# A change to a kernel

A Trainium2 kernel in Tile. Each change is traced through the code before it is run; then its result is given, and at the end why.

## The inputs

From the reference program:

~~~python
D_MODEL = 1024
BATCH = 1
SEQ = 512
DEPTH = 2
HEAD_DIM = 64
HGRN_WIDTH = D_MODEL // 4
HGRN_HEADS = HGRN_WIDTH // HEAD_DIM
HGRN_CHUNK = 64
FOURIER_WIDTH = D_MODEL // 4
FOURIER_GROUPS = FOURIER_WIDTH // HEAD_DIM
ATTN_WIDTH = D_MODEL // 2
ATTN_HEADS = ATTN_WIDTH // HEAD_DIM
MIX_WIDTH = HGRN_WIDTH + FOURIER_WIDTH + ATTN_WIDTH
DILATED_PATTERNS = ((128, 1), (512, 4), (2048, 16))
ROPE_THETA = 10000.0
D_FF = 4 * D_MODEL
RMS_EPS = 1e-6
NEG_BIG = -1e30
IN_SPLITS = (HGRN_WIDTH, HGRN_WIDTH, HGRN_WIDTH, HGRN_WIDTH, HGRN_WIDTH, FOURIER_WIDTH, ATTN_WIDTH, ATTN_WIDTH, ATTN_WIDTH)
IN_WIDTH = sum(IN_SPLITS)
SPLIT_POINTS = [sum(IN_SPLITS[:i + 1]) for i in range(len(IN_SPLITS) - 1)]
kernel_name = "hybrid_hgrn2_fnet_dilated_attn_encoder"
_drawn_inputs = setup_inputs
def setup_inputs(seed: int = 0) -> dict:
    key = jax.random.key(seed)
    ks = jax.random.split(key, 10)
    f32 = jnp.float32
    x = jax.random.normal(ks[0], (BATCH, SEQ, D_MODEL), f32)
    positions = jnp.broadcast_to(jnp.arange(SEQ, dtype=jnp.int32)[None, :], (BATCH, SEQ))
    attn_norm_w = 1.0 + 0.02 * jax.random.normal(ks[1], (DEPTH, D_MODEL), f32)
    w_in = jax.random.normal(ks[2], (DEPTH, D_MODEL, IN_WIDTH), f32) * D_MODEL ** -0.5
    hgrn_lower_bounds = 0.5 * jax.random.normal(ks[3], (DEPTH, 2, HGRN_WIDTH), f32)
    w_out = jax.random.normal(ks[4], (DEPTH, MIX_WIDTH, D_MODEL), f32) * MIX_WIDTH ** -0.5
    mlp_norm_w = 1.0 + 0.02 * jax.random.normal(ks[5], (DEPTH, D_MODEL), f32)
    w_up = jax.random.normal(ks[6], (DEPTH, D_MODEL, D_FF), f32) * D_MODEL ** -0.5
    w_down = jax.random.normal(ks[7], (DEPTH, D_FF, D_MODEL), f32) * D_FF ** -0.5
    final_norm_w = 1.0 + 0.02 * jax.random.normal(ks[8], (D_MODEL,), f32)
    return {"x": x, "positions": positions, "attn_norm_w": attn_norm_w, "w_in": w_in,
            "hgrn_lower_bounds": hgrn_lower_bounds, "w_out": w_out, "mlp_norm_w": mlp_norm_w,
            "w_up": w_up, "w_down": w_down, "final_norm_w": final_norm_w}
def setup_inputs(seed=0):
    import zlib
    import numpy as np
    out = dict(_drawn_inputs(seed))
    spreads = {}
    factors = {'attn_norm_w': 3.82, 'hgrn_lower_bounds': 5.764, 'final_norm_w': 2.994}
    for name, (base, spread) in spreads.items():
        noise = np.random.default_rng([zlib.crc32(name.encode()), seed]).standard_normal(out[name].shape)
        drawn = base * np.exp(spread * noise) if base else spread * noise
        out[name] = __import__('jax').numpy.asarray(drawn.astype(out[name].dtype))
    for name, factor in factors.items():
        out[name] = (out[name] * factor).astype(out[name].dtype)
    return out
~~~

## The kernel

This version passes the check below. Parts that the changes do not touch are left out, as marked.

~~~python
import math
from contextlib import ExitStack
import numpy as np
import concourse.bacc as bacc
import concourse.bass as bass
import concourse.tile as tile
from concourse import mybir
from concourse.bass_utils import run_bass_kernel_spmd
F32 = mybir.dt.float32
FR = mybir.dt.float32r
I32 = mybir.dt.int32
U8 = mybir.dt.uint8
AF = mybir.ActivationFunctionType
OP = mybir.AluOpType
PSUM = bass.MemoryType.PSUM
DRAM = bass.MemoryType.DRAM
D = 1024
S = 512
DEPTH = 2
DFF = 4096
P = 128
KT = D // P
EPS = 1e-6
NEG = -1e30
MAGIC = 12582912.0
NLEV = 5
# ... lines 27 to 41 stand in the diff
    h = np.ldexp(np.rint(m * 4096.0), e - 12)
    l = (a - h).astype(np.float32).astype(np.float64)
    m, e = np.frexp(l)
    l = np.ldexp(np.rint(m * 4096.0), e - 12)
    return h.astype(np.float32), l.astype(np.float32)
def _constants():
    c = {}
    cf = np.zeros((P, 132), np.float32)
    cf[:, :128] = np.eye(P)
    cf[:, 128] = 1.0 / D
# ... lines 52 to 60 left out
    lnc = np.full((P, 896), NEG, np.float32)
    lnc[cnt > 0] = np.log(cnt[cnt > 0].astype(np.float64)).astype(np.float32)
    c["c_lnc"] = lnc
    sel = np.zeros((P, 4, P), np.float32)
    for ch in range(4):
        for f in range(32):
            sel[32 * ch + f, ch, f::32] = 1.0
    c["c_sel"] = sel
    m = np.zeros((P, NLEV, 32), np.float32)
    s = (np.arange(P) % 32)[:, None]
    t = np.arange(32)[None, :]
    for lv in range(NLEV):
# ... lines 73 to 82 left out
    tt = np.arange(S)
# ... lines 84 to 90 left out
def _inv2pi_parts():
# ... lines 92 to 94 left out
    for sh in (14, 12, 12, 12, 12):
# ... lines 96 to 99 left out
        out.append(float(q) * 2.0 ** (-tot))
    return out
class Trunk:
    def __init__(self, ctx, tc, t):
        self.tc, self.nc, self.t = tc, tc.nc, t
        pool = lambda name, bufs, **kw: ctx.enter_context(tc.tile_pool(name=name, bufs=bufs, **kw))
        self.cp = pool("cp", 1)
        self.ps = pool("ps", 1, space=PSUM)
        self.dr = pool("dr", 2, space=DRAM)
        self.clk = 0.0
        self.evt = {}
        self.wlist = self.weight_order()
        self.wnext = []
        self.fresh = []
        self.run()
    def mm(self, out, a, b, **kw):
# ... lines 116 to 122 stand in the diff
        self.clk += 0.107
        self.nc.tensor.transpose(out, a, ident)
    def weave(self, streams):
        live = [[g, 0.0] for g in streams]
        while live:
            while self.fresh:
                live.insert(0, [self.fresh.pop(), 0.0])
            times = [self.evt.get(w, 1e9) if isinstance(w, str) else w for _, w in live]
            i = next((i for i, w in enumerate(times) if w <= self.clk), None)
            if i is None:
                i = min(range(len(live)), key=lambda j: times[j])
                assert times[i] < 1e9, [w for _, w in live]
                self.clk = times[i]
            try:
                live[i][1] = next(live[i][0])
            except StopIteration:
                live.pop(i)
    def psum(self, tag, name):
        return self.ps.tile([P, 512], F32, tag=tag, name=name, bufs=PBUFS[tag])
    def buf(self, tag, shape, name, dt=F32):
        return self.cp.tile(shape, dt, tag=tag, name=name, bufs=BUFS[tag])
    def xk(self, k):
        return self.x[k // 2][:, k % 2, :]
    def setup(self):
        nc, cp, t = self.nc, self.cp, self.t
        self.one = cp.tile([P, 1], F32, name="one")
        nc.vector.memset(self.one, 1.0)
        self.preload(AF.Exp, self.one)
        self.nw = cp.tile([P, 2, DEPTH, KT], F32, name="nw")
# ... lines 152 to 157 left out
        for k in range(1, KT):
# ... lines 159 to 162 left out
    def preload(self, func, src):
        nc = self.nc
        self.nc.scalar.activation(self.buf("pre", [P, 1], f"pre{len(self.wlist)}_{func.name}"), src, func)
    def setup_mixers(self):
        nc, cp, t = self.nc, self.cp, self.t
        self.lnc = cp.tile([P, 896], F32, name="lnc")
        self.mask = cp.tile([P, NLEV, 32], U8, name="mask")
        pos_i = self.buf("tq", [P, P], "pos_i", I32)
        for c in range(4):
# ... lines 172 to 184 stand in the diff
        e = cp.tile([P, DEPTH, 4], F32, name="lbe")
        r = cp.tile([P, 4], F32, name="lbr")
        self.lb = cp.tile([P, DEPTH, 4], F32, name="lbv")
        self.oml = cp.tile([P, DEPTH, 4], F32, name="oml")
        nc.vector.tensor_tensor(m, lbp[:, 0], lbp[:, 1], op=OP.max)
        nc.vector.tensor_tensor(e, lbp, m[:, None, :].to_broadcast([P, DEPTH, 4]), op=OP.subtract)
        nc.scalar.activation(e, e, AF.Exp)
        nc.vector.tensor_tensor(r, e[:, 0], e[:, 1], op=OP.add)
        nc.vector.reciprocal(r, r)
        nc.vector.tensor_tensor(e, e, r[:, None, :].to_broadcast([P, DEPTH, 4]), op=OP.mult)
        nc.vector.tensor_tensor(self.lb[:, 0], e[:, 0], e[:, 0], op=OP.subtract)
        nc.vector.tensor_tensor(self.lb[:, 1], e[:, 0], e[:, 1], op=OP.add)
        nc.vector.tensor_tensor(self.lb[:, 1], self.lb[:, 1], e[:, 0], op=OP.subtract)
        nc.vector.tensor_scalar(self.oml, self.lb, -1.0, 1.0, op0=OP.mult, op1=OP.add)
# ... lines 199 to 208 stand in the diff
        a1 = a1.bitcast(F32)
        v.tensor_tensor(a2, ang, a1, op=OP.subtract)
        c = _inv2pi_parts()
        v.tensor_scalar(acc, a1, c[4], None, op0=OP.mult)
        for a, k in ((a2, 3), (a1, 3), (a2, 2)):
            v.scalar_tensor_tensor(acc, a, c[k], acc, op0=OP.mult, op1=OP.add)
        for a, k in ((a1, 2), (a2, 1), (a1, 1), (a2, 0), (a1, 0)):
            v.tensor_scalar(prod, a, c[k], None, op0=OP.mult)
# ... lines 217 to 223 stand in the diff
                v.tensor_scalar(prod, acc, off, None, op0=OP.add)
            else:
                v.tensor_copy(prod, acc)
            for _ in range(2):
                v.tensor_scalar(rnd, prod, MAGIC, MAGIC, op0=OP.add, op1=OP.subtract)
                v.tensor_tensor(prod, prod, rnd, op=OP.subtract)
            tr = trig[:, i, :]
            nc.scalar.activation(tr, prod, AF.Sin, scale=2.0 * math.pi)
        yield "rb00"
        for i in range(2):
            tr = trig[:, i, :]
            ps = self.psum("tr", f"rope_ps{i}")
            for ch in range(4):
                self.mm(ps[:, ch * P:(ch + 1) * P], sel[:, ch, :], tr, start=True, stop=True)
            nc.scalar.activation(rope[:, i, :], ps, AF.Copy)
        nc.scalar.dma_start(self.rope, rope)
        self.evt["rope"] = self.clk
    def weight_order(self):
        w, o = self.t, []
        for l in range(DEPTH):
            for i in (4, 0, 1, 5, 2, 3, 6, 7, 8, 9, 18, 19, 20, 21, 10, 11, 12, 13, 14, 15, 16, 17, 22, 23):
                o.append((w["w_in"][l, i], f"in{l}_{i}"))
            for i in range(2):
                o.append((i, f"fc{l}_{i}"))
            for m in range(KT):
                o.append((w["w_out"][l, m], f"wo{l}_{m}"))
            for hf in range(2):
# ... lines 251 to 261 left out
    def prefetch(self, after=(None,)):
# ... lines 263 to 309 left out
        v.tensor_scalar(m, ps, EPS, None, op0=OP.add)
# ... lines 311 to 339 left out
    def norm_stats(self, which, layer):
# ... lines 341 to 343 left out
        ps = self.psum("tr", f"nps{which}{layer}")
        for it in range(4):
# ... lines 346 to 352 left out
        for it in range(4):
# ... lines 354 to 356 left out
        nc.scalar.activation(rb, ps2, AF.Copy)
        self.rcol, self.rb = rcol, rb
        self.evt[f"rb{which}{layer}"] = self.clk
    def proj_T(self, name, by_tile=False, tag="mm"):
        h, l = self.weights(name)
        ps = self.psum(tag, f"mm_{name}")
        yield from self.mac3(ps, [(h[:, k * P:(k + 1) * P], l[:, k * P:(k + 1) * P], self.xh[:, k, :], self.xl[:, k, :])
                                  for k in range(KT)], True, True, by_tile)
        return ps
    def proj_tok(self, names, name, xh, xl, evac, tags=("mm", "mm")):
        n = len(tags)
        ps = [self.psum(tag, f"mt_{name}{i}") for i, tag in enumerate(tags)]
        reg = [ps[it * n // 4][:, (it * n % 4) // n * 256:(it * n % 4) // n * 256 + 256] for it in range(4)]
        end = len(names) - (2 if n == 4 else 1)
        for c in range(end + 1):
            hl = [self.weights(wn) for wn in (names[c:] if c == end else names[c:c + 1])]
            for it in range(4):
                ss = slice(it * P, (it + 1) * P)
                for i, (h, l) in enumerate(hl):
                    yield from self.mac3(reg[it],
                                         [(xh(4 * (c + i) + k)[:, ss], xl(4 * (c + i) + k)[:, ss], h[:, k * 256:(k + 1) * 256],
                                           l[:, k * 256:(k + 1) * 256]) for k in range(4)],
                                         c + i == 0 and (n == 4 or it % 2 == 0), c + i == len(names) - 1)
                if c == end and n == 4:
                    evac(it, reg[it])
        if n < 4:
            for it in range(4):
                evac(it, reg[it])
# ... lines 385 to 391 stand in the diff
        for j in range(2):
            zz.append((yield from self.proj_T(f"in{layer}_{2 * p + j}", False, tags[1 + j])))
        self.evt[f"zp{layer}{p}"] = self.clk
    def hgrn_gates(self, layer, p, zq, zz):
        nc = self.nc
        v = nc.vector
        yield f"rb0{layer}"
        yield f"zp{layer}{p}"
        with self.tc.high_priority(offset=HP):
            qn = self.buf("th", [P, S], f"hqn{layer}{p}")
# ... lines 402 to 416 stand in the diff
                v.tensor_tensor(zs, zz[j], self.rb, op=OP.mult)
                sp = self.buf("th", [P, S], f"hsp{layer}{h}")
                nc.scalar.activation(sp, zs, AF.Sigmoid)
                nc.scalar.activation(zs, zs, AF.Sigmoid, scale=-1.0)
                om = self.oml[:, layer, h:h + 1]
                v.tensor_scalar(k[:, j, :], zs, om, None, op0=OP.mult)
                nc.scalar.activation(f[:, j, :], sp, AF.Identity, scale=om, bias=self.lb[:, layer, h:h + 1])
                self.late = v.tensor_tensor(q[:, j, :], qq[:, j, :], f[:, j, :], op=OP.mult)
            self.hgrn_pad(0, k)
        self.hg = getattr(self, "hg", {})
        self.hg[p] = (q, k, f, qq)
        self.evt[f"hz{layer}{p}"] = self.clk + LH[0]
    def hgrn_pad(self, lv, k):
        for lo in (0, 64):
            half = lambda z: z[lo:lo + 64].rearrange("p j s -> p (j s)").rearrange("p (n e b) -> p n e b", e=2, b=1 << lv)[:, :, lo // 64, :]
# ... lines 432 to 439 stand in the diff
                                 lambda k: self.xh[:, k, :], lambda k: self.xl[:, k, :], ev)
        self.evt[f"hv{layer}"] = self.clk + 1.0
    def hgrn_gate(self, layer, p):
        nc = self.nc
        v = nc.vector
        zg = yield from self.proj_T(f"in{layer}_{8 + p}")
        gn = self.buf("th", [P, S], f"hgn{layer}{p}")
        v.tensor_tensor(gn, zg, self.rb, op=OP.mult)
        sg = self.buf("th", [P, S], f"hgs{layer}{p}")
        nc.scalar.activation(sg, gn, AF.Sigmoid)
        v.tensor_tensor(self.gs[:, p, :], gn, sg, op=OP.mult)
        self.evt[f"hg{layer}{p}"] = self.clk + 1.0
    def hgrn_levels(self, layer, p):
        nc = self.nc
        v, mm = nc.vector, self.mm
        yield f"hz{layer}{p}"
        q, k, f, qq = self.hg[p]
        tag = ("tr", "sc")[p]
        tot = f.rearrange("p j s -> p (j s)")
        tots = qq.rearrange("p j s -> p (j s)")
        toff = 0
        wt = self.buf("hw", [P, 2, 4, 32], f"hw{layer}{p}")
        def groups(ps, kk, qq):
            for j in range(2):
                for it in range(4):
                    for g in range(4):
                        c0 = it * P + g * 32
                        cc = j * 128 + it * 32
                        mm(ps[32 * g:32 * g + 32, cc:cc + 32], kk[:, j, c0:c0 + 32], qq[:, j, c0:c0 + 32],
                           start=True, stop=True, skip_group_check=True)
        ps = self.psum(tag, f"hd{layer}{p}")
# ... lines 471 to 473 left out
        at = f.rearrange("p j (a b) -> p j a b", b=P)
        hb = None
        blk = 1
        for lv in range(7):
# ... lines 478 to 489 left out
            else:
                for j in range(2):
                    for it in range(4):
                        c0, c1, c2 = it * P, it * P + 64, it * P + 128
                        mm(hb[j][0:64, c1:c2], k[0:64, j, c0:c1], q[0:64, j, c1:c2], start=True, stop=True, skip_group_check=True)
                        mm(hb[j][64:128, c0:c1], k[64:128, j, c1:c2], q[64:128, j, c0:c1], start=True, stop=True, skip_group_check=True)
                for j in range(2):
                    nc.scalar.activation(at[:, j].rearrange("p a b -> p (a b)"), hb[j], AF.Copy)
            nb = S // blk
            te = tot.rearrange("p (n e) -> p n e", e=2)
            if lv > 0:
                new = tots[:, toff:toff + 2 * nb]
                v.tensor_tensor(new, te[:, :, 0], te[:, :, 1], op=OP.mult)
# ... lines 503 to 505 left out
            with self.tc.high_priority(offset=HP):
                for z, odd, lo in ((k, 0, 0), (k, 1, 64), (q, 1, 0), (q, 0, 64)):
                    zv = z[lo:lo + 64].rearrange("p j s -> p (j s)").rearrange("p (n e b) -> p n e b", e=2, b=blk)
                    dst = zv[:, :, odd, :]
                    v.tensor_tensor(dst, dst, te[lo:lo + 64, :, 1 - odd, None].to_broadcast([64, nb, blk]), op=OP.mult)
                    if z is k and lo == 64 and lv + 1 < NLEV:
                        self.hgrn_pad(lv + 1, k)
            if lv < NLEV:
                v.copy_predicated(wt.rearrange("p a b c -> p (a b) c"), self.mask[:, lv, None, :].to_broadcast([P, 8, 32]),
                                  ps[:, 0:256].rearrange("p (a c) -> p a c", c=32))
            blk *= 2
            yield self.clk + LH[1]
        af = at.rearrange("p j a b -> p (j a) b")
        for g in range(4):
            gs = slice(32 * g, 32 * g + 32)
            v.tensor_copy(af[gs, :, gs], wt[gs].rearrange("p j a b -> p (j a) b"))
        te = tot.rearrange("p (n e) -> p n e", e=2)
# ... lines 523 to 529 stand in the diff
        for j in range(2):
            ps = self.psum(tag, f"hk{layer}{p}{j}")
            for a in range(4):
                self.tp(ps[:, a * P:(a + 1) * P], k[:, j, a * P:(a + 1) * P], self.ident)
            nc.scalar.activation(kt[:, j].rearrange("p a b -> p (a b)"), ps, AF.Copy)
        yield self.clk + LH[2]
        yield f"hv{layer}"
        ps = self.psum(("tr", "sc")[p], f"hs{layer}{p}")
        pss = ps.rearrange("p (j a c) -> p j a c", j=2, a=4)
        for j in range(2):
            h = 2 * p + j
            for a in range(3):
                for dr in range(2):
                    lo = 64 * dr
                    mm(pss[lo:lo + 64, j, a + dr, :], kt[:, j, a + dr, lo:lo + 64], self.hv[:, a + dr, 64 * h:64 * h + 64],
                       start=True, stop=True, skip_group_check=True)
        v.tensor_copy(st[0:64, :, 1, :], pss[0:64, :, 0, :])
        v.tensor_copy(st[64:128, :, 2, :], pss[64:128, :, 3, :])
        for j in range(2):
            for a in (1, 2):
                v.scalar_tensor_tensor(st[0:64, j, a + 1, :], st[0:64, j, a, :], new[0:64, j, a:a + 1], pss[0:64, j, a, :],
                                       op0=OP.mult, op1=OP.add)
                b = 3 - a
                v.scalar_tensor_tensor(st[64:128, j, b - 1, :], st[64:128, j, b, :], new[64:128, j, b:b + 1], pss[64:128, j, b, :],
                                       op0=OP.mult, op1=OP.add)
# ... lines 555 to 561 stand in the diff
                h = 2 * p + j
                mm(po[64 * j:64 * j + 64, ss], self.hv[:, it, 64 * h:64 * h + 64], at[:, j, it, :],
                   start=it == 0, stop=False, skip_group_check=True)
            for j in range(2):
                mm(po[64 * j:64 * j + 64, ss], st[:, j, it, :], q[:, j, ss], start=False, stop=it == 3, skip_group_check=True)
        sq = self.buf("ta", [P, S], f"hsq{layer}{p}")
        nc.scalar.activation(sq, po, AF.Square)
        yield self.clk + LH[4]
        pn = self.psum(("tr", "sc")[p], f"hn{layer}{p}")
        for it in range(4):
            mm(pn[:, 2 * it:2 * it + 2], sq[:, it * P:(it + 1) * P], self.misc[:, 129:131], start=True, stop=True)
        r = self.rsqrt_small(pn[:, 0:8], 8, f"h{layer}{p}")
        yield self.clk + LH[5]
        yield f"hg{layer}{p}"
        pb = self.psum(("tr", "sc")[p], f"hbc{layer}{p}")
        for it in range(4):
            for j in range(2):
                mm(pb[64 * j:64 * j + 64, it * P:(it + 1) * P], r[:, 2 * it + j:2 * it + j + 1].to_broadcast([P, 64]), self.ident,
                   start=True, stop=True, skip_group_check=True)
        rg = self.buf("ta", [P, S], f"hrg{layer}{p}")
        v.tensor_tensor(rg, self.gs[:, p, :], pb, op=OP.mult)
        og = self.buf("ta", [P, S], f"hog{layer}{p}")
        v.tensor_tensor(og, rg, po, op=OP.mult)
# ... lines 585 to 591 stand in the diff
        self.evt[f"mix{layer}{k}"] = self.clk + LM
    def rope_scale(self, layer):
        nc = self.nc
        self.rr = self.buf("rr", [P, 2, S], f"rr{layer}")
        nc.scalar.dma_start(self.rr, self.rope)
        for i in range(2):
            nc.gpsimd.tensor_tensor(self.rr[:, i, :], self.rr[:, i, :], self.rb, op=OP.mult)
    def attn_qk(self, layer, g, which):
# ... lines 600 to 748 stand in the diff
        v = nc.vector
        us = []
        d1 = self.buf("tq", [P, 2, 256], f"d1{layer}", FR)
# ... lines 752 to 758 stand in the diff
        yield self.clk + 1.5
        ab = []
        for it in range(4):
            ps = self.psum("mm", f"f1{layer}{it}")
            ss = slice(it * P, (it + 1) * P)
            for p in range(2):
# ... lines 765 to 803 stand in the diff
        self.fresh.append(self.norm_stats(0, layer))
        if layer == 0:
            self.setup_mixers()
        yield from self.hgrn_proj(layer, 0)
        yield from self.hgrn_proj(layer, 1)
        yield from self.hgrn_values(layer)
        yield from self.hgrn_gate(layer, 0)
        yield from self.hgrn_gate(layer, 1)
        yield from self.attn_values(layer, 0)
        yield from self.attn_values(layer, 1)
        if layer == 0:
            yield "rope"
        self.rope_scale(layer)
        yield from self.attn_proj(layer, 0)
        yield from self.attn_proj(layer, 1)
        yield from self.fourier(layer)
        yield from self.out_proj(layer)
        yield from self.mlp(layer)
    def out_mac(self, ps, h, l, ks):
        return self.mac3(ps, [(h[:, k * P:(k + 1) * P], l[:, k * P:(k + 1) * P], self.mix[k][:, 0, :], self.mix[k][:, 1, :])
                              for k in ks], 0 in ks, KT - 1 in ks)
    def out_proj(self, layer):
# ... lines 826 to 829 left out
        for m in range(KT):
            if m == 0:
                for i in range(2):
                    h, l = self.weights(f"wo{layer}_{i}", i == 0)
                    ps = self.psum("mm", f"mo{layer}{i}")
                    yield from self.out_mac(ps, h, l, (0, 1, 2, 3, 4, 5))
                    part.append((h, l, ps))
                for k in (6, 7):
                    yield f"mix{layer}{k}"
                    yield from self.out_mac(part[0][2], *part[0][:2], (k,))
                self.prefetch()
                ps = part[0][2]
            elif m == 1:
                h, l, ps = part[1]
                yield from self.out_mac(ps, h, l, (6, 7))
            else:
                h, l = self.weights(f"wo{layer}_{m}")
                ps = self.psum("mm", f"mo{layer}{m}")
                yield from self.out_mac(ps, h, l, range(KT))
            xo = self.buf("tq", [P, S], f"xo{layer}{m}")
            nc.sync.dma_start(xo, src[:, m, :])
            nc.vector.tensor_tensor(self.xk(m), xo, ps, op=OP.add)
    def mlp_act(self, layer, f, ps):
# ... lines 853 to 859 stand in the diff
        return a
    def mlp(self, layer):
        nc = self.nc
        last = layer == DEPTH - 1
# ... lines 864 to 876 stand in the diff
                    a.append(self.mlp_act(layer, half * 16 + len(a), ps.pop(0)))
            if last:
# ... lines 879 to 887 stand in the diff
                        cs = slice(q * 256, (q + 1) * 256)
                        d = self.xt[it][:, cs]
                        nc.vector.tensor_tensor(d, d, ps, op=OP.add)
                        if half == 1:
                            st = ss[it]
                            o = xo[it][:, cs]
                            nc.scalar.activation(o, d, AF.Square, accum_out=st[:, q:q + 1])
                            if q == 3:
                                with self.tc.high_priority(offset=HP):
                                    r = self.final_scale(it, st)
                            if q < 3:
                                nc.vector.tensor_tensor(o, d, fw[:, cs], op=OP.mult)
                            if 0 < q < 3:
                                nc.vector.tensor_tensor(st[:, q:q + 1], st[:, q:q + 1], st[:, q - 1:q], op=OP.add)
                            if q == 3:
                                nc.scalar.activation(xo[it][:, 0:512], xo[it][:, 0:512], AF.Copy, scale=r)
                                nc.sync.dma_start(self.t["out"][it * P:(it + 1) * P, 0:512], xo[it][:, 0:512])
# ... lines 905 to 916 stand in the diff
                                                  for k in range(8)], c == 0, c == 1)
                    nc.vector.tensor_tensor(self.xk(m), self.xk(m), ps, op=OP.add)
    def x_tok(self):
        nc = self.nc
        yield self.clk + 20.0
        for it in range(4):
            for hf in range(2):
                ps = self.psum("tr", f"xt{it}{hf}")
                for k in range(4):
                    self.tp(ps[:, k * P:(k + 1) * P], self.xk(4 * hf + k)[:, it * P:(it + 1) * P], self.ident)
                nc.vector.tensor_copy(self.xt[it][:, hf * 512:(hf + 1) * 512], ps)
                yield self.clk + 4.0
        self.evt["xtok"] = self.clk
    def final_scale(self, it, st):
# ... lines 931 to 933 left out
        v.tensor_tensor(s, st[:, 2:3], st[:, 3:4], op=OP.add)
        v.tensor_scalar(m, s, 1.0 / D, EPS, op0=OP.mult, op1=OP.add)
        self.nc.scalar.activation(s, m, AF.Sqrt)
        v.reciprocal(y, s)
        v.scalar_tensor_tensor(e, y, m, y, op0=OP.mult, op1=OP.mult)
        v.tensor_scalar(e, e, -0.5, 1.5, op0=OP.mult, op1=OP.add)
        v.tensor_tensor(r, y, e, op=OP.mult)
# ... lines 941 to 943 left out
        for layer in range(DEPTH):
# ... lines 945 to 949 left out
def _layout(x, positions, attn_norm_w, w_in, hgrn_lower_bounds, w_out, mlp_norm_w, w_up, w_down, final_norm_w):
    a = {}
    cc = np.ascontiguousarray
# ... lines 953 to 1016 left out
~~~

## The check

Each version is built for the chip and then run in the instruction-level simulator with its race detector on. The run must end, and the outputs must be finite and agree with the reference within bounds. A version can fail by a data race, a semaphore race, a deadlock, NaN or inf, wrong values, a read of memory that it has not written, or a refusal by the build. The simulator fills memory that was never written with NaN and refuses most reads of bytes that still belong to an earlier tile. Tile gives a tile its slot at its first write; tiles of one tag take their slots in the order in which the code first writes them, while other ready work may be reordered; a deadlock over slots is found when the kernel is built.

## Change 1, to the kernel above

~~~diff
--- before.py
+++ after.py
@@ -27,15 +27,15 @@
 COLD = 258
 LN = (3.0, 3.5, 8.0)
 LH = (8.0, 5.0, 2.0, 3.0, 1.0, 2.5)
-LA = (5.0, 3.0, 0.8, 1.6)
+LA = (2.5, 3.0, 0.8, 1.6, 0.8)
 LM = 2.0
 HP = 400
 DEEP = 2
 START = "ho{}1"
 QUANT = 4
-BUFS = {"gh": 9, "gm": 8, "ga": 10, "kl": 2, "th": 3, "tq": 3, "ta": 4, "rs": 6, "fss": 4, "ast": 3, "hw": 2,
+BUFS = {"g": 26, "pt": 4, "th": 3, "tq": 3, "ta": 5, "rs": 6, "fss": 4, "ast": 6, "hw": 2,
         "wraw": 3, "wh": 2, "wl": 2, "xh": 1, "xl": 1, "rb": 1, "rr": 1, "pre": 2}
-PBUFS = {"mm": 3, "sc": 2, "tr": 2, "pv": 1}
+PBUFS = {"mm": 2, "sc": 4, "tr": 2}
 def _split12(a):
     a = np.asarray(a, np.float64)
     m, e = np.frexp(a)
@@ -116,7 +116,7 @@
         n = 1
         for d in out.shape[1:]:
             n *= d
-        rate = 2400.0 if b.dtype == FR else 600.0 * 128.0 / max(32, out.shape[0])
+        rate = 2400.0 * (128 // a.shape[0]) if b.dtype == FR else 600.0 * 128.0 / max(32, out.shape[0])
         self.clk += max(n / rate, 0.026)
         self.nc.tensor.matmul(out, a, b, **kw)
     def tp(self, out, a, ident):
@@ -172,13 +172,13 @@
             nc.gpsimd.dma_start(pos_i[32 * c:32 * c + 32], t["pos"][c:c + 1, :].to_broadcast([32, P]))
         mf = self.buf("tq", [P, NLEV, 32], "mask_f")
         nc.sync.dma_start(mf, t["c_mask"])
-        sel = self.buf("gm", [P, 4, P], "sel")
+        sel = self.buf("g", [P, 4, P], "sel")
         nc.sync.dma_start(sel, t["c_sel"])
         nc.sync.dma_start(self.lnc, t["c_lnc"])
         nc.vector.tensor_copy(self.mask, mf)
         self.fresh.append(self.rope_tables(pos_i, sel))
     def new_x(self, name):
-        self.x = [self.buf("gh", [P, 2, S], f"x_{name}{i}") for i in range(KT // 2)]
+        self.x = [self.buf("g", [P, 2, S], f"x_{name}{i}") for i in range(KT // 2)]
     def lower_bounds(self, lbp):
         nc, cp = self.nc, self.cp
         m = cp.tile([P, 4], F32, name="lbm")
@@ -199,10 +199,10 @@
     def rope_tables(self, pos_i, sel):
         nc, cp = self.nc, self.cp
         v = nc.vector
-        tl = self.buf("gm", [P, 8, P], "rope_t")
+        tl = self.buf("g", [P, 8, P], "rope_t")
         ang, acc, prod, rnd, a2 = (tl[:, i, :] for i in range(5))
         trig = tl[:, 5:7, :]
-        a1 = self.buf("gm", [P, P], "rope_a1", FR)
+        a1 = self.buf("g", [P, P], "rope_a1", FR)
         v.tensor_copy(ang, pos_i)
         v.tensor_scalar(ang, ang, self.misc[:, 131:132], None, op0=OP.mult)
         v.tensor_copy(a1, ang)
@@ -217,7 +217,7 @@
             v.tensor_scalar(rnd, prod, MAGIC, MAGIC, op0=OP.add, op1=OP.subtract)
             v.tensor_tensor(prod, prod, rnd, op=OP.subtract)
             v.tensor_tensor(acc, acc, prod, op=OP.add)
-        rope = self.buf("gm", [P, 2, S], "rope")
+        rope = self.buf("g", [P, 2, S], "rope")
         self.rope = self.dr.tile([P, 2, S], F32, tag="drope", name="drope", bufs=1)
         for i, off in enumerate((0.25, 0.0)):
             if off:
@@ -385,7 +385,7 @@
     def hgrn_proj(self, layer, p):
         nc = self.nc
         v = nc.vector
-        tags = (("mm", "mm", "mm"), ("sc", "sc", "pv"))[p]
+        tags = (("mm", "mm", "sc"), ("sc", "sc", "sc"))[p]
         zq = yield from self.proj_T(f"in{layer}_{4 + p}", p == 0, tags[0])
         zz = []
         self.fresh.append(self.hgrn_gates(layer, p, zq, zz))
@@ -402,15 +402,15 @@
             v.tensor_tensor(qn, zq, self.rb, op=OP.mult)
             sg = self.buf("th", [P, S], f"hqs{layer}{p}")
             nc.scalar.activation(sg, qn, AF.Sigmoid)
-            qq = self.buf("gh", [P, 2, S], f"hq_{layer}{p}")
+            qq = self.buf("g", [P, 2, S], f"hq_{layer}{p}")
             for j in range(2):
                 lo = slice(64 * j, 64 * j + 64)
                 ot = slice(64 - 64 * j, 128 - 64 * j)
                 v.tensor_tensor(qq[lo, j, :], qn[lo], sg[lo], op=OP.mult)
                 nc.gpsimd.dma_start(qq[ot, j, :], qq[lo, j, :])
-            q = self.buf("gh", [P, 2, S], f"hx{layer}{p}")
-            k = self.buf("gh", [P, 2, S], f"hy{layer}{p}")
-            f = self.buf("gh", [P, 2, S], f"hf{layer}{p}")
+            q = self.buf("g", [P, 2, S], f"hx{layer}{p}")
+            k = self.buf("g", [P, 2, S], f"hy{layer}{p}")
+            f = self.buf("g", [P, 2, S], f"hf{layer}{p}")
             for j in range(2):
                 h = 2 * p + j
                 zs = self.buf("th", [P, S], f"hzs{layer}{h}")
@@ -432,8 +432,8 @@
             self.nc.scalar.activation(half(self.kp[lv]), half(k), AF.Copy)
     def hgrn_values(self, layer):
         nc = self.nc
-        self.hv = self.buf("gm", [P, 4, 256], f"hv{layer}")
-        self.gs = self.buf("gm", [P, 2, S], f"gs{layer}")
+        self.hv = self.buf("g", [P, 4, 256], f"hv{layer}")
+        self.gs = self.buf("g", [P, 2, S], f"gs{layer}")
         def ev(it, ps):
             nc.scalar.activation(self.hv[:, it, :], ps, AF.Copy, scale=self.rcol[:, it:it + 1])
         yield from self.proj_tok([f"in{layer}_6", f"in{layer}_7"], f"hi{layer}",
@@ -523,7 +523,7 @@
         new = tots[:, toff:toff + 8]
         v.tensor_tensor(new, te[:, :, 0], te[:, :, 1], op=OP.mult)
         new = new.rearrange("p (j a) -> p j a", j=2)
-        kt = self.buf("gh", [P, 2, 4, P], f"hkt{layer}{p}")
+        kt = self.buf("g", [P, 2, 4, P], f"hkt{layer}{p}")
         st = self.buf("ta", [P, 2, 4, 64], f"hst{layer}{p}")
         nc.gpsimd.memset(st[0:64, :, 0, :], 0.0)
         nc.gpsimd.memset(st[64:128, :, 3, :], 0.0)
@@ -555,7 +555,7 @@
         yield self.clk + LH[3]
         if p:
             yield f"ho{layer}0"
-        po = self.psum("pv", f"ho{layer}{p}")
+        po = self.psum("sc", f"ho{layer}{p}")
         for it in range(4):
             ss = slice(it * P, (it + 1) * P)
             for j in range(2):
@@ -585,7 +585,7 @@
         self.mix_in(layer, p, og)
         self.evt[f"ho{layer}{p}"] = self.clk
     def mix_in(self, layer, k, val):
-        m = self.buf("gm", [P, 2, S], f"mix{layer}{k}", FR)
+        m = self.buf("g", [P, 2, S], f"mix{layer}{k}", FR)
         self.nc.scalar.activation(m[:, 0, :], val, AF.Copy)
         self.nc.vector.tensor_tensor(m[:, 1, :], val, m[:, 0, :].bitcast(F32), op=OP.subtract)
         self.mix[k] = m
@@ -600,149 +600,122 @@
         nc = self.nc
         v = nc.vector
         base = 10 + 4 * g + 2 * which
-        p1 = yield from self.proj_T(f"in{layer}_{base}")
-        p2 = yield from self.proj_T(f"in{layer}_{base + 1}")
         cos, sin = self.rr[:, 0, :], self.rr[:, 1, :]
         sc = 0.125 if which == 0 else 1.0
-        hh = self.buf("ga", [P, 2, S], f"qkh{which}{layer}{g}", FR)
-        ll = self.buf("ga", [P, 2, S], f"qkl{which}{layer}{g}", FR)
-        dd = self.dr.tile([4, 192, S], F32, tag=f"d{which}", name=f"d{which}{layer}{g}")
-        dl = self.dr.tile([4, 64, S], F32, tag="dl", name=f"dl{layer}{g}") if which else None
-        for i, (a, b, op) in enumerate(((p1, p2, OP.subtract), (p2, p1, OP.add))):
-            ta = self.buf("tq", [P, S], f"ra{which}{layer}{g}{i}")
+        p1 = yield from self.proj_T(f"in{layer}_{base}")
+        r0 = self.buf("tq", [P, S], f"r0{which}{layer}{g}")
+        r1 = self.buf("tq", [P, S], f"r1{which}{layer}{g}")
+        v.tensor_tensor(r0, p1, cos, op=OP.mult)
+        v.tensor_tensor(r1, p1, sin, op=OP.mult)
+        p2 = yield from self.proj_T(f"in{layer}_{base + 1}")
+        hh = self.buf("g", [P, 2, S], f"qkh{which}{layer}{g}", FR)
+        ll = self.buf("g", [P, 2, S], f"qkl{which}{layer}{g}", FR)
+        for i, (r, tri, op) in enumerate(((r0, sin, OP.subtract), (r1, cos, OP.add))):
             tb = self.buf("tq", [P, S], f"rb{which}{layer}{g}{i}")
-            v.tensor_tensor(ta, a, cos, op=OP.mult)
-            v.tensor_tensor(tb, b, sin, op=OP.mult)
-            v.tensor_tensor(ta, ta, tb, op=op)
-            nc.scalar.activation(hh[:, i, :], ta, AF.Copy, scale=sc)
-            v.scalar_tensor_tensor(ll[:, i, :], ta, sc, hh[:, i, :].bitcast(F32), op0=OP.mult, op1=OP.subtract)
-        hs, ls = (b.bitcast(F32).rearrange("p i t -> p (i t)") for b in (hh, ll))
-        row = lambda d, a: d[:, a:a + 64, :].rearrange("h (r i) t -> h r (i t)", i=2)
-        for a, b in (((64, hs), (128, ls), (0, ls)) if which == 0 else ((0, hs), (64, hs))):
-            nc.sync.dma_start(row(dd, a), b)
-        if which:
-            nc.sync.dma_start(row(dl, 0), ls)
-        return dd, dl
+            v.tensor_tensor(tb, p2, tri, op=OP.mult)
+            v.tensor_tensor(r, r, tb, op=op)
+            nc.scalar.activation(hh[:, i, :], r, AF.Copy, scale=sc)
+            v.scalar_tensor_tensor(ll[:, i, :], r, sc, hh[:, i, :].bitcast(F32), op0=OP.mult, op1=OP.subtract)
+        return hh, ll
     def attn_proj(self, layer, g):
-        dq = yield from self.attn_qk(layer, g, 0)
-        dk = yield from self.attn_qk(layer, g, 1)
-        self.dqk[g] = (dq[0], dk[0], dk[1])
-        self.evt[f"dqk{layer}{g}"] = self.clk + 4.0
+        q = yield from self.attn_qk(layer, g, 0)
+        k = yield from self.attn_qk(layer, g, 1)
+        self.qk[g] = q + k
+        self.evt[f"qk{layer}{g}"] = self.clk + LA[0]
     def attn_values(self, layer, g):
         nc = self.nc
-        va = self.buf("ga", [P, 4, 256], f"va{layer}{g}")
+        va = self.buf("g", [P, 4, 256], f"va{layer}{g}")
         def ev(it, ps):
             nc.scalar.activation(va[:, it, :], ps, AF.Copy, scale=self.rcol[:, it:it + 1])
         yield from self.proj_tok([f"in{layer}_{18 + 2 * g}", f"in{layer}_{19 + 2 * g}"], f"cv{layer}{g}",
                                  lambda k: self.xh[:, k, :], lambda k: self.xl[:, k, :], ev)
         self.va[g] = va
         self.evt[f"va{layer}{g}"] = self.clk + 1.0
-    def attn_load(self, layer, g, pr):
-        nc = self.nc
-        if pr:
-            yield f"qk{layer}{g}0"
-        yield f"dqk{layer}{g}"
-        hs = slice(2 * pr, 2 * pr + 2)
-        qs = self.buf("ga", [P, 2, S], f"qs{layer}{g}{pr}", FR)
-        ks = self.buf("ga", [P, 2, S], f"ks{layer}{g}{pr}", FR)
-        kl = self.buf("kl", [P, S], f"kl{layer}{g}{pr}", FR)
-        dq, dk, dl = self.dqk[g]
-        dq2 = dq[hs].rearrange("a r t -> (a r) t")
-        nc.gpsimd.dma_start(qs, bass.AP(tensor=dq2.tensor, offset=dq2.offset + 64 * S, ap=[[S, P], [P * S, 2], [1, S]]))
-        nc.gpsimd.dma_start(ks, dk[hs, 0:P, :].rearrange("a r t -> r a t"))
-        nc.gpsimd.dma_start(kl, dl[hs].rearrange("a r t -> (a r) t"))
-        self.qk[g, pr] = (qs, ks, kl)
-        self.evt[f"qk{layer}{g}{pr}"] = max(self.clk, self.evt[f"dqk{layer}{g}"]) + LA[0]
     def attn_heads(self, layer):
         nc = self.nc
         v, mm = nc.vector, self.mm
-        tiles = [(g, pr, it, j) for g in range(2) for pr in range(2) for it in range(4) for j in range(2)]
-        n = len(tiles)
-        sc_t, ready, pts, po = {}, {}, {}, {}
+        sets = [(g, it) for g in range(2) for it in range(4)]
+        n = len(sets)
+        sc_t, ready, pts, mix = {}, {}, {}, {}
         def score(i):
-            g, pr, it, j = tiles[i]
-            qs, ks, kl = self.qk[g, pr]
+            g, it = sets[i]
+            qh, ql, kh, kl = self.qk[g]
             ss = slice(it * P, (it + 1) * P)
-            nm = f"{layer}{g}{pr}{j}{it}"
-            lo = slice(64 * j, 64 * j + 64)
-            sc = self.psum("sc", f"sc{nm}")
-            mm(sc, qs[:, j, ss], ks[:, j, :], start=True, stop=False)
-            mm(sc, qs[lo, j, ss], kl[lo], start=False, stop=True)
-            tt = self.buf("ta", [P, S], f"at{nm}")
-            st4 = self.buf("ast", [P, 4], f"ast{nm}")
-            v.tensor_tensor_reduce(tt, sc, self.lnc[:, 384 - it * P:384 - it * P + S], 1.0, -3e38, OP.add, OP.max, st4[:, 0:1])
-            v.tensor_scalar(st4[:, 1:2], st4[:, 0:1], -1.0, None, op0=OP.mult)
-            nc.scalar.activation(tt, tt, AF.Exp, bias=st4[:, 1:2], accum_out=st4[:, 2:3])
-            v.reciprocal(st4[:, 3:4], st4[:, 2:3])
-            v.tensor_scalar(tt, tt, st4[:, 3:4], None, op0=OP.mult)
-            sc_t[i] = tt
-            ready[i] = self.clk + LA[1]
-        def turn(i):
-            g, pr, it, j = tiles[i]
-            if j == 0:
-                pts[i // 2] = self.buf("ga", [P, 2, 4, P], f"pt{layer}{g}{pr}{it}")
-            pt, tt = pts[i // 2], sc_t.pop(i)
-            tr = self.psum("tr", f"at_tr{layer}{g}{pr}{j}{it}")
+            nm = f"{layer}{g}{it}"
+            sc = [self.psum("sc", f"sc{nm}{h}") for h in range(4)]
+            prod = [(a, b, j) for a, b in ((qh, kh), (qh, kl), (ql, kh)) for j in range(2)]
+            for r, (a, b, j) in enumerate(prod):
+                for h in range(4):
+                    lo = slice(32 * h, 32 * h + 32)
+                    mm(sc[h], a[lo, j, ss], b[lo, j, :], start=r == 0, stop=r == len(prod) - 1)
+            for h in range(4):
+                tt = self.buf("ta", [P, S], f"at{nm}{h}")
+                st4 = self.buf("ast", [P, 4], f"ast{nm}{h}")
+                v.tensor_tensor_reduce(tt, sc[h], self.lnc[:, 384 - it * P:384 - it * P + S], 1.0, -3e38, OP.add, OP.max, st4[:, 0:1])
+                v.tensor_scalar(st4[:, 1:2], st4[:, 0:1], -1.0, None, op0=OP.mult)
+                nc.scalar.activation(tt, tt, AF.Exp, bias=st4[:, 1:2], accum_out=st4[:, 2:3])
+                v.reciprocal(st4[:, 3:4], st4[:, 2:3])
+                v.tensor_scalar(tt, tt, st4[:, 3:4], None, op0=OP.mult)
+                sc_t[4 * i + h] = tt
+                ready[4 * i + h] = self.clk + LA[1] + LA[4] * h
+        def turn(j):
+            i, h = divmod(j, 4)
+            g, it = sets[i]
+            pt = pts[j] = self.buf("pt", [P, 4, P], f"pt{layer}{g}{it}{h}")
+            tt = sc_t.pop(j)
+            tr = self.psum("tr", f"at_tr{layer}{g}{it}{h}")
             for jt in range(4):
                 self.tp(tr[:, jt * P:(jt + 1) * P], tt[:, jt * P:(jt + 1) * P], self.ident)
-            nc.scalar.activation(pt[:, j], tr.rearrange("p (a b) -> p a b", b=P), AF.Copy)
-            ready["t", i] = self.clk + LA[2]
+            nc.scalar.activation(pt, tr.rearrange("p (a b) -> p a b", b=P), AF.Copy)
+            ready["t", j] = self.clk + LA[2]
         def value(i):
-            g, pr, it, _ = tiles[i]
+            g, it = sets[i]
             ss = slice(it * P, (it + 1) * P)
             if it == 0:
-                po[g, pr] = self.psum("pv", f"ao{layer}{g}{pr}")
-            o, pt, va = po[g, pr], pts.pop(i // 2), self.va[g]
-            for jt in range(4):
-                for j in range(2):
-                    hh = 2 * pr + j
-                    mm(o[64 * j:64 * j + 64, ss], va[:, jt, 64 * hh:64 * hh + 64], pt[:, j, jt, :],
-                       start=it == 0 and jt == 0, stop=jt == 3, skip_group_check=True)
-            if it == 3:
-                self.mix_in(layer, 4 + 2 * g + pr, o)
-                ready["p"] = self.clk + LA[3]
-        never = 1e9
+                mix[g] = [self.buf("g", [P, 2, S], f"mix{layer}{4 + 2 * g + pr}", FR) for pr in range(2)]
+            o, va = self.psum("tr", f"ao{layer}{g}{it}"), self.va[g]
+            first = True
+            for pr in range(2):
+                for jt in range(4):
+                    for j in range(2):
+                        h = 2 * pr + j
+                        mm(o[64 * j:64 * j + 64, pr * P:(pr + 1) * P], va[:, jt, 64 * h:64 * h + 64], pts[4 * i + h][:, jt, :],
+                           start=pr == 0 and jt == 0, stop=jt == 3, skip_group_check=True)
+            for pr in range(2):
+                m, ov = mix[g][pr], o[:, pr * P:(pr + 1) * P]
+                nc.scalar.activation(m[:, 0, ss], ov, AF.Copy)
+                v.tensor_tensor(m[:, 1, ss], ov, m[:, 0, ss].bitcast(F32), op=OP.subtract)
+                if it == 3:
+                    self.mix[4 + 2 * g + pr] = m
+                    self.evt[f"mix{layer}{4 + 2 * g + pr}"] = self.clk + LM
         si = ti = vi = 0
-        while vi < n // 2:
+        while vi < n:
             pick = []
-            if ti > 2 * vi + 1:
-                w = ready["t", 2 * vi + 1]
-                if tiles[2 * vi][2] == 0:
-                    w = max(w, ready.get("p", 0.0))
-                pick.append((w, 2))
-            if ti < si:
+            if ti >= 4 * vi + 4:
+                pick.append((ready["t", 4 * vi + 3], 2))
+            if ti < 4 * si:
                 pick.append((ready[ti], 1))
-            if si < n and si - ti < DEEP and (si // 2 - vi) < 3:
-                g, pr, it, j = tiles[si]
+            if si < n and 4 * si - ti < 4 * DEEP and si - vi < 2:
+                g, it = sets[si]
                 w = 0.0
-                if it == 0 and j == 0:
-                    w = max(self.evt.get(f"{e}", never) for e in (f"qk{layer}{g}{pr}", f"va{layer}{g}", START.format(layer)))
-                if w < never:
-                    pick.append((w, 0))
-            if not pick:
-                yield f"qk{layer}{g}{pr}"
-                yield f"va{layer}{g}"
-                yield START.format(layer)
-                continue
+                if it == 0:
+                    for e in (f"qk{layer}{g}", f"va{layer}{g}", START.format(layer)):
+                        yield e
+                pick.append((0.0, 0))
             now = [c for w, c in pick if w <= self.clk]
             if not now:
                 yield min(w for w, c in pick)
                 continue
             c = max(now)
             if c == 2:
-                value(2 * vi)
+                value(vi)
                 vi += 1
             elif c == 1:
                 turn(ti)
                 ti += 1
             else:
-                g, pr, it, j = tiles[si]
                 score(si)
                 si += 1
-                if it == 3 and j == 1:
-                    self.evt[f"ah{layer}{g}{pr}"] = self.clk
-                    if g == 0:
-                        self.fresh.append(self.attn_load(layer, 1, pr))
             yield 0.0
     def fourier(self, layer):
         nc, t = self.nc, self.t
@@ -752,7 +725,7 @@
         nc.gpsimd.dma_start(d1, t["c_d1"].rearrange("h p a b -> p h (a b)"))
         for p in range(2):
             pu = yield from self.proj_T(f"in{layer}_{22 + p}")
-            u = self.buf("gh", [P, 2, S], f"fu{layer}{p}", FR)
+            u = self.buf("g", [P, 2, S], f"fu{layer}{p}", FR)
             nc.scalar.activation(u[:, 0, :], pu, AF.Copy)
             v.tensor_tensor(u[:, 1, :], pu, u[:, 0, :].bitcast(F32), op=OP.subtract)
             us.append(u)
@@ -765,39 +738,38 @@
                 yield from self.mac3(ps[:, p * 256:(p + 1) * 256], [(us[p][:, 0, ss], us[p][:, 1, ss], d1[:, 0, :], d1[:, 1, :])], p == 0, True)
             tm = self.buf("th", [P, S], f"ft{layer}{it}")
             nc.scalar.activation(tm, ps, AF.Copy, scale=self.rcol[:, it:it + 1])
-            a = self.buf("gh", [P, 2, 2, 256], f"fab{layer}{it}", FR)
+            a = self.buf("g", [P, 2, 2, 256], f"fab{layer}{it}", FR)
             nc.scalar.activation(a[:, 0].rearrange("p a b -> p (a b)"), tm, AF.Copy)
             v.tensor_tensor(a[:, 1].rearrange("p a b -> p (a b)"), tm, a[:, 0].rearrange("p a b -> p (a b)").bitcast(F32), op=OP.subtract)
             ab.append(a)
             yield 0.0
         yield self.clk + 2.5
-        pq = [[None, None], [None, None]]
+        pq = [None, None]
         for i in range(2):
             ch, cl = self.weights(f"fc{layer}_{i}")
             for p in range(2):
                 ps = self.psum("mm", f"f2{layer}{p}{i}")
                 yield from self.mac3(ps[:, 0:COLD], [(ab[it][:, 0, p, i * P:(i + 1) * P], ab[it][:, 1, p, i * P:(i + 1) * P],
                                                      ch[:, it * COLD:(it + 1) * COLD], cl[:, it * COLD:(it + 1) * COLD]) for it in range(4)], True, True)
-                pq[p][i] = ps
-                if i == 1:
-                    qq = self.buf("th", [P, S], f"fq{layer}{p}")
-                    nc.scalar.activation(qq[:, 0:257], pq[p][1][:, 0:257], AF.Copy)
+                if i == 0:
+                    cc = self.buf("tq", [P, S], f"fq{layer}{p}")
+                    nc.scalar.activation(cc[:, 0:257], ps[:, 0:257], AF.Copy)
+                    pq[p] = cc
+                else:
                     yy = self.buf("th", [P, S], f"fy{layer}{p}")
-                    v.tensor_tensor(yy[:, 0:257], pq[p][0][:, 0:257], qq[:, 0:257], op=OP.subtract)
-                    v.tensor_tensor(yy[:, 511:256:-1], pq[p][0][:, 1:256], qq[:, 1:256], op=OP.add)
+                    v.tensor_tensor(yy[:, 0:257], pq[p][:, 0:257], ps[:, 0:257], op=OP.subtract)
+                    v.tensor_tensor(yy[:, 511:256:-1], pq[p][:, 1:256], ps[:, 1:256], op=OP.add)
                     self.mix_in(layer, 2 + p, yy)
                     yield self.clk + (1.5 if p == 0 else 0.0)
     def side(self, layer):
         yield f"ho{layer}0"
         yield f"ho{layer}1"
-        self.fresh.append(self.attn_load(layer, 0, 0))
-        self.fresh.append(self.attn_load(layer, 0, 1))
         yield from self.attn_heads(layer)
     def main(self, layer):
         nc = self.nc
         self.mix = [None] * 8
-        self.dqk, self.qk, self.va = {}, {}, {}
-        self.kp = [self.buf("ga", [P, 2, S], f"kp{layer}{lv}") for lv in range(NLEV)]
+        self.qk, self.va = {}, {}
+        self.kp = [self.buf("g", [P, 2, S], f"kp{layer}{lv}") for lv in range(NLEV)]
         for lv in range(NLEV):
             nc.gpsimd.memset(self.kp[lv], 0.0)
         self.norm_operands(0, layer)
@@ -853,7 +825,7 @@
         nc = self.nc
         r = self.buf("ta", [P, S], f"mr{layer}{f}")
         nc.vector.scalar_tensor_tensor(r, ps, 0.0, self.rb, op0=OP.max, op1=OP.mult)
-        a = self.buf("ga" if f % 16 < 10 else "gm", [P, 2, S], f"ma{layer}{f}", FR)
+        a = self.buf("g", [P, 2, S], f"ma{layer}{f}", FR)
         nc.scalar.activation(r, r, AF.Square)
         nc.scalar.activation(a[:, 0, :], r, AF.Copy)
         nc.vector.tensor_tensor(a[:, 1, :], r, a[:, 0, :].bitcast(F32), op=OP.subtract)
@@ -864,13 +836,13 @@
         self.norm_operands(1, layer)
         self.fresh.append(self.norm_stats(1, layer))
         if last:
-            self.xt = [self.buf("gh", [P, D], f"xtok{it}") for it in range(4)]
+            self.xt = [self.buf("g", [P, D], f"xtok{it}") for it in range(4)]
             self.fresh.append(self.x_tok())
         for half in range(2):
             a, ps = [], []
             for f in range(16):
-                ps.append((yield from self.proj_T(f"up{layer}_{half * 16 + f}", half == 0 and f == 0)))
-                if half == 0 and f < 2:
+                ps.append((yield from self.proj_T(f"up{layer}_{half * 16 + f}", half == 0 and f == 0, ("mm", "sc")[f % 2])))
+                if half == 0 and f < 3:
                     continue
                 yield f"rb1{layer}"
                 while ps:
@@ -879,9 +851,9 @@
                 if half == 0:
                     yield "xtok"
                 if half == 1:
-                    fw = self.buf("gh", [P, D], "fw")
+                    fw = self.buf("g", [P, D], "fw")
                     nc.sync.dma_start(fw, self.t["fw"].to_broadcast([P, D]))
-                    xo = [self.buf("gh", [P, D], f"fo{it}") for it in range(4)]
+                    xo = [self.buf("g", [P, D], f"fo{it}") for it in range(4)]
                     ss = [self.buf("fss", [P, 8], f"fss{it}") for it in range(4)]
                 for q in range(4):
                     def ev(it, ps, q=q):
@@ -905,12 +877,12 @@
                                 nc.vector.scalar_tensor_tensor(o, d, r, fw[:, cs], op0=OP.mult, op1=OP.mult)
                                 nc.vector.tensor_scalar(xo[it][:, 512:768], xo[it][:, 512:768], r, None, op0=OP.mult)
                                 nc.sync.dma_start(self.t["out"][it * P:(it + 1) * P, 512:], xo[it][:, 512:])
-                    tags = ("mm", "mm", "tr", "sc") if half == 1 and q == 3 else ("mm", "mm")
+                    tags = ("mm", "mm", "tr", "sc") if half == 1 and q == 3 else (("mm", "mm"), ("sc", "sc"))[q % 2]
                     yield from self.proj_tok([f"dt{layer}_{half}{q}{c}" for c in range(4)], f"dt{half}{q}",
                                              lambda k: a[k][:, 0, :], lambda k: a[k][:, 1, :], ev, tags)
             else:
                 for m in range(KT):
-                    ps = self.psum("mm", f"md{layer}{half}{m}")
+                    ps = self.psum(("mm", "sc")[m % 2], f"md{layer}{half}{m}")
                     for c in range(2):
                         h, l = self.weights(f"dn{layer}_{half}{m}{c}")
                         yield from self.mac3(ps, [(h[:, k * P:(k + 1) * P], l[:, k * P:(k + 1) * P], a[8 * c + k][:, 0, :], a[8 * c + k][:, 1, :])
~~~

### Trace

**Step 1. Hunks in order.**
- Constants: `gh` 9, `gm` 8 and `ga` 10 become `"g": 26`; `kl` 2 goes; `"pt": 4` is new; `ta` 4→5, `ast` 3→6. PSUM becomes mm 2, sc 4, tr 2; `pv` goes. `LA` has five entries.
- `mm`: only the clock estimate changes.
- Rope, `new_x`, gates, `hv`, `gs`, `hkt`, mix, `kp`, `fu`, `fab`, `ma`, `xtok`, `fw`, `fo`: tag becomes `g`.
- `hgrn_proj`: tags (mm, mm, sc) and (sc, sc, sc). `po` moves to `sc`.
- `attn_qk`: no DRAM round trip; it returns `hh, ll`. `attn_load` goes.
- `attn_heads`: four heads per set, K=32 matmuls, one `pt` tile per head, output `ao` in `tr`.
- `fourier`: the cosine half is copied to a `tq` tile.
- `mlp`: PSUM tags alternate mm and sc.

**Step 2. Space.** PSUM: 2+4+2 = 8 banks. SBUF in the tags shown: 27·4096 + 2·2048 = 114688 before, 26·4096 + 4·2048 = 114688 after. Then `ta` adds 2048 and `ast` three small tiles. With `xh`, `xl` and the weight slots taken at their evident sizes the total is near 212,000 bytes against about 212,800. The allocations of those tiles are left out, so the sum cannot be closed exactly; nothing printed exceeds it.

**Step 3. Score operands.** `mm(sc[h], a[lo, j, ss], b[lo, j, :], ...)` with `lo` = 32h..32h+32. Do those rows hold head h? The removed view `"h (r i) t -> h r (i t)"` with `d` of four heads maps partition 32h+r to head h, so yes. Both halves j and the three products accumulate: six matmuls per head. Row tiles start at 0, 32, 64, 96, which the Trainium skill on TensorE allows. Do different row tiles meet in one bank? Each head has its own `sc` tile, hence its own bank. Closed.

**Step 4. `value` accumulation.** `start=pr == 0 and jt == 0` occurs once for each j, on partitions 0–63 and 64–127, thus different quadrants. The Trainium skill on PSUM says the first matmul clears bits over the whole bank in its quadrants, so pr=1 columns find clear bits and overwrite at jt=0, then add. Values are sound.

**Step 5. Fourier.** `cc[:, 0:257]` is written; reads cover 0:257 and 1:256. Each DVE instruction has one PSUM input. The sign order stays C−S and C+S. Two `fq` tiles fit `tq` after `d1` is finished with. Closed.

**Step 6. Slots of `sc` and `mm` in the projections.** p=0 holds two mm and one sc, p=1 three sc: four sc in all. `hgrn_values` needs two mm, released by `qn` and the first `zs`; those need three `th` tiles and no `g` tile. So `hv`, which is first written after `hq` in `g` order, cannot block. Before scoring, `START` waits for `ho1`, by which time the levels' sc tiles are consumed.

**Step 7. Slots of `g`.** A crowded moment: kp 5, gates 8, hv, gs, va 2, qk 8 = 25, then fu. The kp slots come back from the levels, which need no further `g` tile until `hkt`. After that, 20 plus fu 2 plus fab 4 = 26, and fu is freed by the f1 matmuls, giving room for both `hkt`. Progress continues.

**Step 8. MLP tags.** f0 mm, f1 sc, f2 mm, f3 sc before the first act: two of each, which fits.

**Step 9. `ta`.** score(0) and score(1) want eight `tt` with five slots. The sixth waits for a turn's transposes, which need no later `ta` tile. Not a cycle.

**Step 10. `pt` and `tr` together.** Can turns of set 1 stand before `value(0)` in code order, and how many? `turn` takes a `tr` tile, transposes, then copies to `pt`. `value` takes a `tr` tile `ao` and reads pts 4i..4i+3. There are 4 `pt` slots and 2 `tr` slots.

Let T be the clock at the end of score(0). 24 matmuls of 512/9600 = 0.053 make 1.28. `ready[h]` = T+3+0.8h: 3.0, 3.8, 4.6, 5.4. At once si=1, ti=0: `4 * si - ti < 4 * DEEP` is 4<8 and `si - vi < 2` is 1<2, so score(1) follows, with ready[4..7] = 4.28, 5.08, 5.88, 6.68.

A turn advances the clock by 4·0.107 = 0.428. Turn 3 starts at 5.4 and ends at 5.83; `ready["t", 3]` = 6.63. At 5.83 value(0) is not ready, turn 4 is (4.28): traced, clock 6.26. At 6.26, 6.63 is still ahead and turn 5 is ready (5.08): traced, clock 6.69. Only now is value(0) chosen.

**Step 11. What that order means for slots.** In code order `tr` gives at_tr4, at_tr5, ao0. pts 0–3 fill all four `pt` slots and are freed only by the matmuls of value(0). at_tr4 and at_tr5 are written by transposes that need only `tt`; they take both `tr` slots. Their release needs `nc.scalar.activation(pt, tr...)` into `pt` tiles 4 and 5, which wait for pts 0–3. value(0) needs a `tr` slot for `ao`, which comes after at_tr5 in its tag. Copy 4 waits for value(0), value(0) waits for copy 4 or 5: a cycle. With only one early turn, `ao` would get the second bank and there would be none.

**Step 12. Could another stream move the clock between turns 4 and 5?** `weave` takes the first live stream that is ready, and `attn_heads` yields 0.0 after each piece. If `side` stands before `main`, it continues uninterrupted; interruptions before turn 3 only make turns 4 and 5 more certainly ready. The order in the list is in left-out lines of `run`. If `main` stood first and was ready, it might advance the clock past 6.63 and avoid the cycle.

**Step 13. Later sets.** value(0) takes 32·0.107 = 3.4, so from set 2 on the turns are spread and value comes first. The danger is the first pair of sets in each layer.

**Step 14. Weighing.** Arithmetic, operands and PSUM bits hold. The one fault followed to its end is the slot cycle between `pt` and `tr` at the first two sets, which the build would find. It depends on the unseen stream order, so some chance of passing remains. The forecast is a deadlock.

Verdict before the run: it deadlocks (chance of passing: 40 in 100).

### Result

The version deadlocked.

~~~text
DeadlockException: Deadlock detected!
Tile rr1_7059 (needed by I-7060, InstDMACopy from kernel.py::596) is waiting for a slot of tag 'rr' of pool 'cp' (bufs=1); all of that tag's slots are held by rr0_1656.
Tile pt0010_2052 (needed by I-2058, InstActivation from kernel.py::669) is waiting for a slot of tag 'pt' of pool 'cp' (bufs=4); all of that tag's slots are held by pt0000_2009, pt0001_2016, pt0002_2023, pt0003_2045.
Tile ao000_2068 (needed by I-2069, InstMatmult from kernel.py::121) is waiting for a slot of tag 'tr' of pool 'ps' (bufs=2); all of that tag's slots are held by at_tr0010_2053, at_tr0011_2060.
Tile at0023_2152 (needed by I-2154, InstCustomDveAnt from kernel.py::654) is waiting for a slot of tag 'ta' of pool 'cp' (bufs=5); all of that tag's slots are held by at0012_1983, at0013_1990, at0020_2131, at0021_2138, at0022_2145.
Tile sc0033_2183 (needed by I-2187, InstMatmult from kernel.py::121) is waiting for a slot of tag 'sc' of pool 'ps' (bufs=4); all of that tag's slots are held by sc0023_2106, sc0030_2180, sc0031_2181, sc0032_2182.
Tile r1101_2363 (needed by I-2365, InstTensorTensor from kernel.py::609) is waiting for a slot of tag 'tq' of pool 'cp' (bufs=3); all of that tag's slots are held by r0001_2030, r0101_2362, r1001_2031.
Tile wh_fc0_0_2825 (needed by I-2827, InstDMACopy from kernel.py::270) is waiting for a slot of tag 'wh' of pool 'cp' (bufs=2); all of that tag's slots are held by wh_in0_22_2366, wh_in0_23_2411.
Tile mm_in0_22_2417 (needed by I-2418, InstMatmult from kernel.py::121) is waiting for a slot of tag 'mm' of pool 'ps' (bufs=2); all of that tag's slots are held by mm_in0_16_2337, mm_in0_17_2372.
Tile wl_fc0_0_2826 (needed by I-2828, InstDMACopy from kernel.py::271) is waiting for a slot of tag 'wl' of pool 'cp' (bufs=2); all of that tag's slots are held by wl_in0_22_2367, wl_in0_23_2412.
[cut]
~~~

## Trying a fix

Steps 10 and 11 found this fault. In the message, `pt0010` needs a slot that `pt0000` to `pt0003` hold until value(0); `ao000`, its output, needs one of the two `tr` slots that `at_tr0010` and `at_tr0011` hold until they are copied to `pt`. A repair has to code value(0) before those turns.

~~~diff
--- before.py
+++ after.py
@@ -694,5 +694,5 @@
             if ti >= 4 * vi + 4:
                 pick.append((ready["t", 4 * vi + 3], 2))
-            if ti < 4 * si:
+            if ti < min(4 * si, 4 * vi + 4):
                 pick.append((ready[ti], 1))
             if si < n and 4 * si - ti < 4 * DEEP and si - vi < 2:
~~~

Turns of a set now come after the previous set's value, so four `pt` slots suffice and no transpose bank waits for one ahead of `ao`. Some choice always remains in `pick`: a value, a turn or a score. No space is added. The other waits printed look like followers of the cycle. The message is cut, and later phases and the new `g` order have not been run, so a hidden second fault is the main risk. Chance of passing: 77 in 100.

The patched version passed the check.

The patched version passed, so the run confirms that holding the turns back removes the deadlock; it was not run on a chip. The patch cures the fault. It gives up transposes of the next set ahead of a value. "A repair has to code value(0) before those turns" is too strong: by step 11 one early turn leaves a `tr` slot for `ao`, so value(0) need only precede the second. That looser bound was not run.

## Why change 1 failed

One stated rule and the message decide the case. The check's description states that tiles of one tag are first written in the order of the code, and the message's slot accounting shows who holds what. `if ti < 4 * si:` bounded turns only by scored sets. Before the change the output tile had a tag that no transpose uses, `self.psum("pv", ...)`, so transposes could not occupy its bank.

On a chip. The build stops while the instructions are being ordered, so no program exists and nothing reaches a chip.

The trace in hindsight. The forecast of a deadlock was right. Steps 10 and 11 decided it: exactly two early turns come before the output tile. The patched version's pass bears them out.

Step 13 is false in "value(0) takes 32·0.107 = 3.4": the loops give 2·4·2 = 16 matmuls, about 1.7. Its claim about which later sets are in danger rests on that number and was not tested.

Step 12 left open the stream order in left-out lines. `r0001_2030` and `r1001_2031` fall between `pt0002_2023` and `pt0003_2045`, so the main stream did run between turns, yet turns 4 and 5 still came before `value(0)`. Step 2's total of near 212,000 bytes rested on left-out allocations; the pass shows that the tiles fit, not the total itself.

To carry over. When a change moves a consumer's output tile into the tag its producers use, count how many producers can be traced ahead of that consumer. If they can fill the shared tag while their own outputs wait for slots that only the consumer frees, the build deadlocks.
